# A change to a kernel

A Trainium2 kernel in raw Bass. Each change is traced through the code before it is run; then its result is given, and at the end why.

## The inputs

From the reference program:

~~~python
D_MODEL = 1024
BATCH = 1
SEQ = 512
DEPTH = 1
CHUNK = 64
N_LEFT_CHUNKS = 8
BAND = (N_LEFT_CHUNKS + 1) * CHUNK
A_HEADS = 8
A_HEAD_DIM = 64
A_WIDTH = A_HEADS * A_HEAD_DIM
REL_CLIP = 256
B_HEADS = 8
B_HEAD_DIM = 64
B_WIDTH = B_HEADS * B_HEAD_DIM
IDX_HEADS = 8
IDX_DIM = 32
TOPK_MAX = 256
Q_BLOCK = 128
ROPE_THETA = 500000.0
ROT_DIM_B = B_HEAD_DIM // 4
ROT_DIM_IDX = IDX_DIM // 4
EPS = 1e-6
NEG = -1e30
SPLIT_SIZES = (
    A_WIDTH, A_WIDTH, A_WIDTH, A_WIDTH,
    B_WIDTH, B_HEAD_DIM, B_HEAD_DIM, B_WIDTH,
    IDX_HEADS * IDX_DIM, IDX_DIM, IDX_HEADS,
    D_MODEL, D_MODEL,
)
IN_WIDTH = sum(SPLIT_SIZES)
DEPTH_2 = 2
N_MIXERS = 2
N_A_LAYERS = (DEPTH_2 + 1) // 2
N_B_LAYERS = DEPTH_2 // 2
HG_HEADS = 6
HG_KDIM = 128
HG_VDIM = 128
HG_CHUNK = 64
HG_F = HG_HEADS * HG_KDIM
HG_V = HG_HEADS * HG_VDIM
MLA_HEADS = 6
MLA_Q_LORA = 384
MLA_KV_LORA = 256
MLA_NOPE = 128
MLA_ROPE = 64
MLA_QK = MLA_NOPE + MLA_ROPE
MLA_VDIM = 128
ROPE_THETA_2 = 10000.0
MIX_W = 768
def setup_inputs(seed=0):
    out = dict(first_inputs(seed))
    for name, value in second_inputs(seed + 1).items():
        if name != "x":
            out[name + "_2"] = value
    return out
def setup_inputs(seed=0):
    import zlib
    import numpy as np
    out = dict(_drawn_inputs(seed))
    spreads = {}
    factors = {'norm_gain': 3.452,
     'b_merge': 8.0,
     'rel_bias': 5.569,
     'mix_norm_g_2': 3.402,
     'ffn_norm_g_2': 2.84,
     'mem_norm_g_2': 8.0,
     'mem_q_norm_g_2': 8.0,
     'mem_k_norm_g_2': 8.0,
     'conv_b_2': 2.913,
     'hg_lb_logits_2': 2.902,
     'hg_out_norm_g_2': 4.622,
     'mla_qa_norm_g_2': 8.0,
     'mla_kva_norm_g_2': 8.0,
     'mla_q_norm_g_2': 8.0,
     'mla_k_norm_g_2': 8.0}
    for name, (base, spread) in spreads.items():
        noise = np.random.default_rng([zlib.crc32(name.encode()), seed]).standard_normal(out[name].shape)
        drawn = base * np.exp(spread * noise) if base else spread * noise
        out[name] = __import__('jax').numpy.asarray(drawn.astype(out[name].dtype))
    for name, factor in factors.items():
        out[name] = (out[name] * factor).astype(out[name].dtype)
    return out
~~~

## The kernel

This version passes the check below. Parts that the changes do not touch are left out, as marked.

~~~python
import itertools
from contextlib import ExitStack
import numpy as np
import concourse.bass as bass
from concourse import mybir
F32 = mybir.dt.float32
F32R = mybir.dt.float32r
I32 = mybir.dt.int32
I8 = mybir.dt.int8
ALU = mybir.AluOpType
ACT = mybir.ActivationFunctionType
P = 128
TOK = 512
NT = TOK // P
D = 1024
KD = D // P
# ... lines 17 to 27 left out
HG = 6
LEVELS = [64, 32, 16, 8, 4, 2, 1]
MLH = 6
FF = 22
RING = 4
SPLIT = 2
# ... lines 34 to 43 left out
class Job:
    def __init__(self, slabs, banks, kts, empties):
        self.slabs, self.banks, self.kts, self.empties = slabs, banks, kts, empties
        self.done = slabs[-1] + 1
    def bank(self, t=0):
        return PLACE[self.banks[t]]
def plan_stream():
    jobs, emptied, place, before, n, u, at_ = {}, [], [], [], 0, 0, 0
    count = {"act": 0, "dve": 0}
    latest = {}
    def add(name, nslab, nbank, kts, who, among=(0, 1, 2, 3)):
        nonlocal n, u, at_
        jobs[name] = Job(list(range(n, n + nslab)), list(range(u, u + nbank)), kts, who)
        n += nslab
        for _ in range(nbank):
            count[who] += 1
            emptied.append((who, count[who]))
            b = among[at_ % len(among)]
            at_ = at_ % len(among) + 1
            place.append(b)
            before.append(latest.get(b))
            latest[b] = u
            u += 1
# ... lines 67 to 89 left out
    for k in range(2):
        add(f"qm0{k}", 1, 1, KD, "act")
    for k in range(HG):
        add(f"hf{k}", 1, 1, KD, "act")
    for k in range(HG):
        add(f"hq{k}", 1, 1, KD, "act")
# ... lines 96 to 102 stand in the diff
            add(f"wo{l}{k}", 1, 1, KD, "dve")
        for k in range(FF):
            add(f"ua{l}_{k}", 1, 1, KD, "dve")
            add(f"ub{l}_{k}", 1, 1, KD, "dve")
# ... lines 107 to 127 left out
    return jobs, emptied, place, before, n
JOBS, EMPTIED, PLACE, BEFORE, NSLAB = plan_stream()
NSLAB = -(-(NSLAB + SPLIT) // RING) * RING
SQB = {0: 0, 1: KD, 3: 2 * KD}
ACC = {0: 0, 1: KD - 1, 2: 2 * (KD - 1), 3: 2 * KD - 1, 4: 3 * KD - 2, 5: 3 * KD - 1, 6: 3 * KD}
XLB = {0: 0, 1: KD, 3: 3 * KD}
LATE = {4: 0, 5: KD, 6: 2 * KD}
# ... lines 135 to 141 stand in the diff
        groups[group] = (len(groups), names, m, nt)
        for a, name in enumerate(names):
            if group == "qn":
                plan[name] = (len(plan), [idx + a, idx + MLH + a // 2])
            else:
                plan[name] = (len(plan), list(range(idx + parts * a, idx + parts * a + parts)))
        idx = plan[names[-1]][1][-1] + 1
# ... lines 149 to 154 stand in the diff
TURN = (_t1, _t2, float(2 * np.pi - _t1 - _t2))
HALFTURN = 3.1415925
ROUND = 12582912.0
def build(nc, stream, xt_in, memt_in, pars, convp, consts, rope_tabs, toep, masks8, resets, cz_in, pos_in, out):
    with ExitStack() as ctx:
# ... lines 160 to 163 left out
        def bank(name):
            return ctx.enter_context(nc.psum_tensor(name, [P, TOK], F32))
        def sem(name):
            return ctx.enter_context(nc.semaphore(name))
# ... lines 168 to 177 left out
        LBC = at("LBC", [P, 6 * HG], 87)
        CW = at("CW", [P, 2, FF, 8], 88)
        SB = at("SB", [P, 2, TOK], 90)
        PB = at("PB", [P, 3, TOK], 94)
        PT = at("PT", [P, 2, TOK], 100)
        SQ = at("SQ", [P, 2, TOK], 104)
        RS = at("RS", [P, TOK], 108)
        TMP = at("TMP", [P, 2, TOK], 110)
# ... lines 186 to 195 left out
        GA = at("GA", [P, 4, TOK], A0 + 32)
        GB = at("GB", [P, 4, TOK], A0 + 40)
# ... lines 198 to 209 left out
        YAH = at("YAH", [P, 4, TOK], A0 + 0, F32R)
        YAL = at("YAL", [P, 4, TOK], A0 + 8, F32R)
        YBL = at("YBL", [P, 4, TOK], A0 + 16, F32R)
        YBH = at("YBH", [P, 4, TOK], A0 + 24, F32R)
# ... lines 214 to 218 left out
        YH = at("YH", [P, KD, TOK], A0 + 0, F32R)
        YL = at("YL", [P, KD, TOK], A0 + 16, F32R)
        HB = at("HB", [P, HG, TOK], A0 + 0)
        HKQ = at("HKQ", [P, 2 * HG, TOK], A0 + 20)
        HK, HQ = HKQ[:, 0:HG, :], HKQ[:, HG:2 * HG, :]
        HV = at("HV", [P, NT, HG * P], A0 + 44)
        HGT = at("HGT", [P, HG, TOK], A0 + 56)
# ... lines 226 to 242 left out
        CQH = at("CQH", [P, 3, TOK], A0 + 44, F32R)
        CQL = at("CQL", [P, 3, TOK], A0 + 50, F32R)
# ... lines 245 to 248 left out
        CKH = at("CKH", [P, 2, TOK], A0 + 72, F32R)
        CKL = at("CKL", [P, 2, TOK], A0 + 76, F32R)
# ... lines 251 to 254 left out
        YLM = at("YLM", [P, 2, TOK], A0 + 68, F32R)
        ROOT1 = at("ROOT1", [P, TOK], A0 + 28)
        HALF = [slice(0, DH), slice(DH, P)]
        def keys_and_queries(h, m):
            return bass.AP(tensor=HKQ[:, h, :].tensor, offset=TOK * h,
                           ap=[[2 * HG * TOK, P], [2 * m, TOK // (2 * m)], [HG * TOK + m, 2], [1, m]])
        DBS = ctx.enter_context(nc.psum_tensor("DB", [P, 4, TOK], F32))
        SC = [bank(f"SC{i}") for i in range(2)]
        TB = bank("TB")
        OB = bank("OB")
        DB = [DBS[:, i, :] for i in range(4)] + [TB[:, :]]
        RB = [TB, OB]
# ... lines 267 to 273 stand in the diff
            if idx < QN0:
                return SQ[:, idx % 2, :]
            return (SQ[:, 0, :], SQ[:, 1, :], PB[:, 0, :], PB[:, 1, :])[(idx - QN0) % 4]
        def flat(t):
            return t if len(t.shape) == 2 else t.rearrange("p o n -> p (o n)")
        def col(name, i=0):
            c = COLS[name][0] + i
            return PAR[:, c:c + 1]
        raw_in = [sem(f"raw_in{i}") for i in range(RING)]
        hi_done = sem("hi_done")
        lo_done = sem("lo_done")
        slab_used = sem("slab_used")
        act_emptied = sem("act_emptied")
        dve_emptied = sem("dve_emptied")
# ... lines 288 to 321 left out
        exp_done = sem("exp_done")
# ... lines 323 to 326 left out
        pv_done = sem("pv_done")
        o_out = sem("o_out")
        zb_used = sem("zb_used")
        za_gate = sem("za_gate")
        hs_sq = sem("hs_sq")
        hs_ss = sem("hs_ss")
        hs_std = sem("hs_std")
        hs_done = sem("hs_done")
# ... lines 335 to 337 left out
        lv_e = sem("lv_e")
        lv_x = sem("lv_x")
# ... lines 340 to 351 left out
        sin_neg = sem("sin_neg")
        dve_chain = sem("dve_chain")
        act_chain = sem("act_chain")
# ... lines 355 to 361 stand in the diff
        out_done = sem("out_done")
        OUT2 = (OB, DB[3])
        EX = (DB[2], DB[3])
        SCORE = {"ab": (SC[0], SC[1]), "m0": (SC[0], SC[1]),
                 "l": (SC[0], SC[1], TB, DB[2]), "m1": (SC[0], SC[1], TB, DB[0])}
        SHIFT = (SB[:, 0, :], SB[:, 1, :], SQ[:, 0, :], SQ[:, 1, :])
# ... lines 368 to 373 left out
        def steps_a():
            for p in range(4):
                for i in range(NT):
                    for e in range(2):
# ... lines 378 to 380 left out
                        yield dict(qk=[(QA[r, p, P * i:P * i + P], KA[r, p, 0:w])], w=w,
                                   bias=TP[:, p % 2, e, TOK - w:TOK],
                                   v=[VA[:, s, DH * h:DH * h + DH] for s in range(i + 1)],
                                   bank=OUT2[p % 2], o=OUT2[p % 2][r, P * i:P * i + P], first=(i == 0 and e == 0), last=(i == NT - 1 and e == 1),
                                   kind="a", grp=p)
        def steps_b():
            for p in range(4):
                for i in range(NT):
                    for e in range(2):
# ... lines 390 to 392 left out
                        yield dict(qk=[(QB[r, p, P * i:P * i + P], KBT[r, 0:w])], w=w,
                                   bias=CHB if i == 0 else MB[:, off:off + w],
                                   v=[VB[:, s, :] for s in range(i + 1)],
                                   bank=OUT2[p % 2], o=OUT2[p % 2][r, P * i:P * i + P], first=(i == 0 and e == 0), last=(i == NT - 1 and e == 1),
                                   kind="b", grp=p)
        def steps_m(l):
            q = QM if l == 0 else QM1
            for p in range(2):
                for i in range(NT):
                    for e in range(2):
                        r = slice(DH * e, DH * e + DH)
                        h = 2 * p + e
                        yield dict(qk=[(q[r, p, P * i:P * i + P], MKT[l][r, p, :])], w=MEM,
                                   bias=CZ[:, 0:MEM],
                                   v=[MVT[l][:, s, DH * h:DH * h + DH] for s in range(2)],
                                   bank=OB, o=OB[r, P * i:P * i + P], first=(i == 0 and e == 0), last=(i == NT - 1 and e == 1),
                                   kind=f"m{l}", grp=p)
        def steps_l():
            for j in range(0, MLH, 2):
                for i in range(NT):
                    for e in range(2):
                        h, r = j + e, HALF[e]
                        w = P * (i + 1)
                        yield dict(qk=[(QN[:, h, P * i:P * i + P], KN[:, h, 0:w]),
# ... lines 417 to 419 left out
                                   bank=OUT2[e], o=OUT2[e][:, P * i:P * i + P], first=(i == 0), last=(i == NT - 1),
                                   kind="l", grp=h)
        segments, g = {}, 0
# ... lines 423 to 435 left out
        def _(sp):
# ... lines 437 to 444 left out
            with sp.Fori(1, NSLAB // RING) as it:
                for j in range(RING):
                    sp.wait_ge(lo_done, it * RING + (j - RING + 1))
                    sp.dma_start(RAW[:, j, :], stream[bass.ds(it * RING + j, 1)].rearrange("o p n -> (o p) n")
                                 ).then_inc(raw_in[j], 16)
            for m in range(KD):
                sp.wait_ge(dve_emptied, EMPTIED[JOBS[f"dn1{m}"].banks[0]][1])
# ... lines 452 to 454 left out
        def _(pool):
            def low(j, n):
                s = j % SPLIT
                pool.wait_ge(hi_done, n + 1)
                nc.gpsimd.tensor_tensor(WL[:, s, :], RAW[:, j, :], WH[:, s, :].bitcast(F32),
                                        ALU.subtract).then_inc(lo_done, 1)
            def lows(first, end):
                a, b = -(-first // RING), end // RING
                for n in range(first, a * RING):
                    low(n % RING, n)
                with pool.Fori(a, b) as it:
                    for j in range(RING):
                        low(j, it * RING + j)
                for n in range(b * RING, end):
# ... lines 469 to 476 stand in the diff
                    e = SB[:, l % 2, :]
                    if l >= 2:
                        pool.wait_ge(lv_x, 9 * h + l - 1)
                    elif h:
                        pool.wait_ge(lv_x, 9 * h - 2 * (l == 0))
                    if l < 7:
# ... lines 483 to 486 left out
                        nc.gpsimd.tensor_tensor(ev[:, :, 1, :], bv[:, :, 1, :], ref, ALU.subtract)
                        nc.gpsimd.tensor_tensor(ev[:, :, 0, :], ref, bv[:, :, 0, :], ALU.subtract).then_inc(lv_e, 1)
                    else:
# ... lines 490 to 497 stand in the diff
        def _(pe):
            mm = nc.tensor.matmul
            def wait_empty(u):
                if BEFORE[u] is not None:
                    who, c = EMPTIED[BEFORE[u]]
                    pe.wait_ge(act_emptied if who == "act" else dve_emptied, c)
# ... lines 504 to 506 left out
            def feature_tiles(name, hi, lo, n=TOK, xready=None, inputs=None):
                job = JOBS[name]
                u = job.banks[0]
                wait_empty(u)
                o = DB[job.bank()][:, 0:n]
                for k in range(job.kts):
                    sl = job.slabs[k // 8]
                    s, c = sl % SPLIT, slice(P * (k % 8), P * (k % 8) + P)
                    if k % 8 == 0:
                        pe.wait_ge(lo_done, sl + 1)
                    if xready is not None:
                        pe.wait_ge(xl_done, xready + k + 1)
                    if inputs is not None:
                        pe.wait_ge(*inputs(k))
                    mm(o, WH[:, s, c], hi(k), start=(k == 0), stop=False)
                    mm(o, WH[:, s, c], lo(k), start=False, stop=False)
                    last = mm(o, WL[:, s, c], hi(k), start=False, stop=(k == job.kts - 1))
                    if k % 8 == 7 or k == job.kts - 1:
                        last.then_inc(slab_used, 1)
                    yield
# ... lines 527 to 574 left out
            def sum_cols(o, sq, mat, start=True, stop=True, step=None):
                m, nt = mat.shape[-1], sq.shape[-1] // P
# ... lines 577 to 591 left out
            def attention(seg, banks_read, beside=None, pieces=1):
# ... lines 593 to 595 left out
                for k in range(n + 3):
# ... lines 597 to 607 left out
                    if k >= 3:
# ... lines 609 to 613 left out
                        _, pt = flipped(pair[0])
# ... lines 615 to 617 left out
                        last.then_inc(pv_done, 1)
                    if 2 <= k < n + 2:
# ... lines 620 to 622 left out
                        tb, _ = flipped(pair[0])
# ... lines 624 to 633 left out
            def emptied(name, by=act_emptied):
                return by, EMPTIED[JOBS[name].banks[-1]][1]
            def head_sum(group, a, part=0):
                q0, names, m, nt = GROUPS[group]
                bank_, c0 = SUMS_AT[group]
                idxs = HEADS[names[a]][1]
# ... lines 640 to 646 stand in the diff
                    mat = BONES[:, 0:P:DH] if part else mat
                    sum_cols(o, sq, mat, part == 0 and a == 0, part == 1 and a == MLH - 2, 2).then_inc(hs_ss, 1)
                else:
                    sum_cols(o, sq, mat, part == 0, part == len(idxs) - 1).then_inc(hs_ss, 1)
            def head_spread(name, bank_=None):
                q = HEADS[name][0]
                pe.wait_ge(hs_bc, q + 1)
                if q >= 2 and name[:2] != "ho":
                    pe.wait_ge(hs_done, q - 1)
                group = name[:2] if name[:2] in GROUPS else name[:3] if name[:3] in GROUPS else name
                n = TOK if group[:2] == "ho" else P * GROUPS[group][3]
                src = HB[:, int(name[2]), :] if group[:2] == "ho" else RH[q % 2]
                spread(bank_ if bank_ is not None else (SC[1], OB)[q % 2], src[:, 0:n]).then_inc(hs_rb, 1)
# ... lines 660 to 709 left out
            for k in range(KD):
                feature_job(f"o1_{k}", lambda j: MH[:, j, :], lambda j: ML[:, j, :],
                            inputs=(lambda j: (zb_used, j + 1)) if k == 0 else None)
# ... lines 713 to 746 left out
            for k in range(HG):
                feature_job(f"hq{k}", xh, xl)
            pe.wait_ge(hs_done, HEADS["qm01"][0] + 1)
            attention(segments["m0"], [], itertools.chain(*(token_tiles(f"hv{k}", xh, xl, 384) for k in range(2))), 2)
            n = 0
            pe.wait_ge(*emptied("hv1"))
# ... lines 753 to 761 stand in the diff
                    if n >= 2:
                        pe.wait_ge(lv_cp, n - 1)
                    o = SC[n % 2]
# ... lines 765 to 781 left out
                    if l == 0:
                        gate = feature_tiles(f"hg{h}", xh, xl)
# ... lines 784 to 790 left out
                else:
                    pe.wait_ge(o_out, 10)
                slot = {(0, 1): 0, (1, 2): 1, (2, 3): 2, (0, 2): 3, (1, 3): 4, (0, 3): 5}
                for i in range(NT):
                    for j in range(i + 1):
# ... lines 796 to 808 stand in the diff
                for k, _ in enumerate(feature_tiles(f"ub{l}_0", xh, xl)):
                    if k == 3:
                        norm_spread(ni)
# ... lines 812 to 814 left out
                s0, u0 = ja.slabs[0], ja.banks[0]
                d0 = EMPTIED[u0 - 4][1]
                with pe.Fori(1, FF // 2) as it:
                    for j in range(4):
                        pe.wait_ge(dve_emptied, it * 4 + (d0 + j))
                        pe.wait_ge(lo_done, it * 4 + (s0 + j + 1))
# ... lines 821 to 827 left out
                        last.then_inc(slab_used, 1)
                jd = JOBS[f"dn{l}0"]
                s0, u0 = jd.slabs[0], jd.banks[0]
                d0 = EMPTIED[BEFORE[u0]][1]
                with pe.Fori(0, KD // 4) as it:
                    for j in range(4):
                        pe.wait_ge(dve_emptied, it * 4 + (d0 + j))
                        o = DB[j][:, :]
                        for k in range(FF):
# ... lines 837 to 843 left out
                            mm(o, WH[:, s, c], GL[:, k, :], start=False, stop=False)
                            last = mm(o, WL[:, s, c], GH[:, k, :], start=False, stop=(k == FF - 1))
                            if k % 8 == 7 or k == FF - 1:
# ... lines 847 to 853 stand in the diff
                if k == 3:
                    norm_spread(5)
            feature_job("cq2", xh, xl)
            for k in range(2):
                feature_job(f"ckv{k}", xh, xl)
# ... lines 859 to 867 left out
            cq, ckv = (lambda j: CQH[:, j, :], lambda j: CQL[:, j, :]), (lambda j: CKH[:, j, :], lambda j: CKL[:, j, :])
            pe.wait_ge(hs_done, HEADS["cq"][0] + 1)
# ... lines 870 to 932 left out
        def _(act):
            A = nc.scalar.activation
            split_next = [0]
# ... lines 936 to 940 left out
            def split_past(name):
                while split_next[0] < JOBS[name].done + SPLIT:
                    high(split_next[0])
                    split_next[0] += 1
            def job_ready(name):
                split_past(name)
                act.wait_ge(slab_used, JOBS[name].done)
            def evac(name, dst, func=ACT.Copy, t=0, width=TOK, **kw):
                job_ready(name)
                A(dst, DB[JOBS[name].bank(t)][:, 0:width], func, **kw).then_inc(act_emptied, 1)
# ... lines 951 to 968 left out
            def late_tile(k, dk, b, gain):
# ... lines 970 to 972 left out
                A(flat(X[:, dk, :]), DB[b][:, :], ACT.Copy).then_inc(x_back, 1)
# ... lines 974 to 976 left out
            def head_square(idx, src, n=TOK):
                if idx >= QN0 + 4:
                    act.wait_ge(hs_ss, idx - 3)
                elif idx >= QN0:
                    act.wait_ge(hs_ss, QN0)
                elif idx >= 2:
                    act.wait_ge(hs_ss, idx - 1)
                A(square_at(idx)[:, 0:n], src, ACT.Square).then_inc(hs_sq, 1)
            def group_std(group, scale, eps):
                g, names, m, nt = GROUPS[group]
                act.wait_ge(hs_ss, HEADS[names[-1]][1][-1] + 1)
                if group == "kn":
                    act.wait_ge(kn_sum, 1)
                if g >= 2:
                    act.wait_ge(hs_bc, HEADS[list(GROUPS.values())[g - 1][1][0]][0])
                bank_, c = SUMS_AT[group]
# ... lines 993 to 1001 stand in the diff
                            act.wait_ge(bm_done, g + 1)
                            if g >= 4:
                                act.wait_ge(tr_done, g // 2 - 1)
                            A(PROB[g % 4][:, 0:s["w"]], SHIFT[g % 4][:, 0:s["w"]], ACT.Exp, scale=-1.0,
                              bias=ST[:, g % 4:g % 4 + 1], accum_out=ST[:, 8 + g % 4:9 + g % 4]).then_inc(exp_done, 1)
                            if after is not None:
                                after(s)
                    if k >= 1:
                        s = seg[k - 1][0]
                        act.wait_ge(tr_done, s["g"] // 2 + 1)
                        if s["g"]:
                            act.wait_ge(pv_done, s["g"] // 2)
                        tb, pt = flipped(s)
                        A(pt, tb, ACT.Copy).then_inc(pt_done, 1)
# ... lines 1016 to 1063 left out
            def next_bias(s):
                done, at_ = divmod(s["g"] // 2 - 5, 4)
# ... lines 1066 to 1116 left out
            act.wait_ge(act_emptied, EMPTIED[JOBS["qm01"].banks[0]][1])
            for k in range(2):
                head_square(HEADS[f"qm0{k}"][1][0], QM[:, k, :])
            for k in range(HG):
# ... lines 1121 to 1125 left out
                A(HK[:, k, :], b[:, :], ACT.Sigmoid, scale=-1.0).then_inc(act_emptied, 1)
            act.wait_ge(lb_done, 1)
            for k in range(HG):
                act.wait_ge(act_emptied, EMPTIED[JOBS[f"hf{k}"].banks[0]][1])
                A(HB[:, k, :], HB[:, k, :], ACT.Ln, scale=LBC[:, 30 + k:31 + k], bias=LBC[:, 24 + k:25 + k]).then_inc(hf_ln, 1)
            for k in range(HG):
                evac(f"hq{k}", HQ[:, k, :], ACT.Silu)
            def values(k):
                for t in range(NT):
                    evac(f"hv{k}", HV[:, t, 384 * k:384 * k + 384], t=t, width=384)
# ... lines 1136 to 1148 stand in the diff
                act.wait_ge(ho_out, h + 1)
                square(h, HQ[:, h, :])
            def square(use, src):
                if use >= 2:
                    act.wait_ge(hs_ss, HEADS[f"ho{use - 2}"][1][0] + 1)
                A(TMP[:, use % 2, :], src, ACT.Square).then_inc(hs_sq, 1)
# ... lines 1155 to 1195 stand in the diff
                    late_tile(LATE[ni] + k, k, JOBS[f"wo{l}{k}"].bank(), col(f"ffn{l}", k))
                norm_std(ni)
                ja = JOBS[f"ua{l}_0"]
                s0, u0, base = ja.slabs[0], ja.banks[0], FF * l
                with act.Fori(0, FF // 2) as it:
                    for jj in range(2):
                        for e, dst in ((0, SB), (1, PB)):
                            j = 2 * jj + e
                            w = CW[:, l, bass.ds(it * 2 + jj, 1), :].rearrange("p o c -> p (o c)")
                            high(s0 + j + SPLIT, it, 4)
                            if e == 0:
                                act.wait_ge(cv_g, it * 2 + (base + 2 * l + jj + 1))
                            act.wait_ge(scaled, it * 4 + (2 * base + j + 1))
                            A(dst[:, jj, :], DB[j][:, :], ACT.Identity, scale=w[:, 4 * e + 2:4 * e + 3],
                              bias=w[:, 4 * e + 3:4 * e + 4]).then_inc(cv_i, 1)
                        act.wait_ge(dve_emptied, it * 4 + (EMPTIED[u0 + 2 * jj][1]))
                        A(PT[:, jj, :], SB[:, jj, :], ACT.Silu).then_inc(cv_s, 1)
                s0 = JOBS[f"dn{l}0"].slabs[0]
                with act.Fori(0, KD // 4) as it:
                    for j in range(12):
                        high(s0 + j + SPLIT, it, 12)
                        if l == 0 and j % 3 == 2:
                            k, g = it * 4 + (LATE[5] + j // 3), COLS["mix1"][0] + j // 3
                            late_tile(k, bass.ds(it * 4 + j // 3, 1), j // 3, PAR[:, bass.ds(it * 4 + g, 1)])
                split_next[0] = s0 + 3 * KD + SPLIT
# ... lines 1221 to 1277 left out
        def _(dve):
            V = nc.vector
            chain = [0]
            def link(ins):
                chain[0] += 1
                ins.then_inc(dve_chain, 1)
                dve.wait_ge(dve_chain, chain[0])
# ... lines 1285 to 1295 left out
            def norm(ni, srcs, halfway=None):
# ... lines 1297 to 1304 left out
                for a in range(len(srcs) + 1):
                    if a == KD and halfway is not None:
                        halfway()
                    if a < len(srcs):
                        src, gain, _ = srcs[a]
# ... lines 1310 to 1319 left out
            def split_out(hi, lo, src, signal=None):
                link(V.tensor_copy(hi, src))
                last = V.tensor_tensor(lo, src, hi.bitcast(F32), ALU.subtract)
# ... lines 1323 to 1333 left out
            def add_to_x(name, k):
# ... lines 1335 to 1338 left out
                sq = PB[:, 2, :] if k == 0 else PB[:, 1, :]
                link(V.tensor_tensor(sq, X[:, k, :], X[:, k, :], ALU.mult))
                if k:
                    last = V.tensor_tensor(PB[:, 2, :], PB[:, 2, :], sq, ALU.add)
# ... lines 1343 to 1350 left out
            def group_roots(group):
                g, names, m, nt = GROUPS[group]
                dve.wait_ge(hs_std, HEADS[names[-1]][0] + 1)
                n = m * nt * len(names)
                link(V.reciprocal(HR[:, g % 2, 0:n, 0], HR[:, g % 2, 0:n, 0]))
            def head_copy(group, a, dst=None):
                g, names, m, nt = GROUPS[group]
                q = HEADS[names[a]][0]
                if dst is None:
                    dst = RH[q % 2]
                    if q >= 2:
                        dve.wait_ge(hs_rb, q - 1)
                w = m * nt
                c = slice(w * a, w * a + w)
                if group == "qn":
                    c = slice(8 * (a // 2) + a % 2, 8 * (a // 2) + 8, 2)
                V.tensor_copy(dst[:, 0:P * nt].rearrange("p (t n) -> p t n", n=P // m),
                              HR[:, g % 2, c, :].broadcast_to([P, w, P // m])).then_inc(hs_bc, 1)
# ... lines 1369 to 1372 left out
            def group_out(s):
                dve.wait_ge(pv_done, s["g"] // 2 + 1)
                p, src = s["grp"], s["bank"][:, :]
                if s["kind"] in "ab":
                    gate, hi, lo = (GA, YAH, YAL) if s["kind"] == "a" else (GB, YBH, YBL)
# ... lines 1378 to 1381 left out
                else:
                    hi, lo, t = {"m0": (YH, YL, 6 + p), "m1": (YH1, YL1, 6 + p), "l": (YH1, YL1, p)}[s["kind"]]
                link(V.tensor_copy(hi[:, t, :], src))
                yield
                low = YLM[:, p, :] if s["kind"] == "m0" else lo[:, t, :]
# ... lines 1387 to 1393 stand in the diff
                        g = s["g"]
                        dve.wait_ge(exp_done, g + 1)
                        V.reciprocal(ST[:, 16 + g % 4:17 + g % 4], ST[:, 8 + g % 4:9 + g % 4]).then_inc(sums_done, 1)
# ... lines 1397 to 1400 left out
                for k in range(n + 4):
# ... lines 1402 to 1405 left out
                    if k < n:
                        for s in seg[k]:
# ... lines 1408 to 1411 left out
                            if g >= 4:
                                dve.wait_ge(exp_done, g - 3)
                            V.tensor_tensor_reduce(out=SHIFT[g % 4][:, 0:s["w"]], in0=s["score"][:, 0:s["w"]], in1=s["bias"],
                                                   scale=-1.0, scalar=3.0e38, op0=ALU.add, op1=ALU.min,
                                                   accum_out=ST[:, g % 4:g % 4 + 1]).then_inc(bm_done, 1)
                    if k >= 4:
                        leaving += [group_out(s) for s in seg[k - 4] if s["last"]]
                    while leaving and seg[0][0]["kind"][0] == "m" and next(leaving[0], "left") != "left":
                        pass
# ... lines 1421 to 1430 stand in the diff
            mx, lb, om = LBC[:, 18:24], LBC[:, 24:30], LBC[:, 30:36]
            link(V.tensor_tensor(mx, lg[0], lg[1], ALU.max))
            link(V.tensor_tensor(mx, mx, lg[2], ALU.max))
            for j in range(2):
                link(V.tensor_tensor(LBC[:, 6 * j:6 * j + 6], lg[j], mx, ALU.subtract))
            V.tensor_tensor(LBC[:, 12:18], lg[2], mx, ALU.subtract).then_inc(lb_e, 1)
# ... lines 1437 to 1505 left out
            for l in range(2):
                for k in range(2):
# ... lines 1508 to 1510 left out
                    V.scalar_tensor_tensor(MKT[l][:, k, :], MKT[l][:, k, :], col(f"mk{l}"), r, ALU.mult, ALU.mult).then_inc(hs_done, 1)
# ... lines 1512 to 1514 left out
            for k in range(2):
                r = head_root(f"qm0{k}")
                V.scalar_tensor_tensor(QM[:, k, :], QM[:, k, :], col("mq0"), r, ALU.mult, ALU.mult).then_inc(hs_done, 1)
            dve.wait_ge(hg_in, 32)
            dve.wait_ge(lb_done, 1)
            for k in range(HG):
                dve.wait_ge(hf_ln, k + 1)
# ... lines 1522 to 1534 stand in the diff
                V.tensor_tensor(YL[:, h, :], bank_, YH[:, h, :].bitcast(F32), ALU.subtract).then_inc(hs_done, 1)
            for h in range(HG):
                b, q_, k_ = HB[:, h, :], HQ[:, h, :], HK[:, h, :]
                def weigh(l):
                    n = 10 * h + l
                    e = EX[l % 2][:, :]
                    if l < 7:
                        dve.wait_ge(lv_x, 9 * h + l + 1)
# ... lines 1543 to 1548 left out
                    else:
                        dve.wait_ge(lv_x, 9 * h + 9)
# ... lines 1551 to 1559 left out
                def place(l):
# ... lines 1561 to 1575 left out
                    elif l == 7:
                        V.copy_predicated(PT[:, h % 2, :].rearrange("p (t n) -> p t n", t=NT),
                                          MSK[:, DH * 7:].rearrange("p (t n) -> p t n", t=1).broadcast_to([P, NT, P]),
                                          s[:, :].rearrange("p (t n) -> p t n", t=NT)).then_inc(lv_cp, 1)
                    else:
                        a, b_ = (0, 4) if l == 8 else (4, 6)
                        V.tensor_copy(AX[:, a:b_, :].rearrange("p t n -> p (t n)"), s[:, 0:P * (b_ - a)]).then_inc(lv_cp, 1)
# ... lines 1583 to 1614 stand in the diff
                    j = JOBS[f"wo{l}{k}"]
                    dve.wait_ge(slab_used, j.done)
                    V.tensor_tensor(DB[j.bank()], DB[j.bank()], X[:, k, :], ALU.add).then_inc(sum_made, 1)
                    late_low(LATE[ni] + k, k, j.bank(), col(gain, k))
                dve.wait_ge(squared, LATE[ni] + KD)
                V.tensor_copy(PB[:, 2, :], SC[1][:, :]).then_inc(acc_done, 1)
                dve.wait_ge(std_done, ni + 1)
# ... lines 1622 to 1624 left out
                s0, u0, base, c0 = ja.slabs[0], ja.banks[0], FF * l, chain[0]
                d0 = EMPTIED[u0][1]
                V.drain().then_inc(cv_g, 2)
                with dve.Fori(0, FF // 2) as it:
                    for jj in range(2):
                        pair = it * 2 + (base + jj)
                        for e, dst in ((0, SB), (1, PB)):
                            j = 2 * jj + e
                            dve.wait_ge(slab_used, it * 4 + (s0 + j + 1))
# ... lines 1634 to 1653 left out
                s0, u0 = jd.slabs[0], jd.banks[0]
# ... lines 1655 to 1768 left out
        t, slabs = tiles(w), JOBS[name].slabs
# ... lines 1770 to 1899 left out
~~~

## The check

Each version is built for the chip and then run in the instruction-level simulator with its race detector on. The run must end, and the outputs must be finite and agree with the reference within bounds. A version can fail by a data race, a semaphore race, a deadlock, NaN or inf, wrong values, a read of memory that it has not written, or a refusal by the build. The simulator fills memory that was never written with NaN and refuses most reads of bytes that still belong to an earlier tile.

## Change 1, to the kernel above

~~~diff
--- before.py
+++ after.py
@@ -96,7 +96,7 @@
     for k in range(2):
         add(f"hv{k}", 4, NT, KD, "act")
     for k in range(HG):
-        add(f"hg{k}", 1, 1, KD, "act", (0,))
+        add(f"hg{k}", 1, 1, KD, "dve", (0,))
     at_ = 0
     def ffn(l):
         for k in range(KD):
@@ -135,7 +135,8 @@
 def plan_heads():
     plan, idx, groups = {}, 0, {}
     for group, names, parts, m, nt in (("mk", [f"mk{l}{k}" for l in range(2) for k in range(2)], 1, 2, MEM // P),
-                                       ("qm0", ["qm00", "qm01"], 1, 2, NT), ("hoa", [f"ho{h}" for h in range(4)], 1, 1, NT), ("hob", ["ho4", "ho5"], 1, 1, NT),
+                                       ("qm0", ["qm00", "qm01"], 1, 2, NT), ("hoa", ["ho0", "ho1", "ho2"], 1, 1, NT),
+                                       ("hob", ["ho3", "ho4"], 1, 1, NT), ("hoc", ["ho5"], 1, 1, NT),
                                        ("cq", ["cq"], 3, 1, NT), ("ckv", ["ckv"], 2, 1, NT),
                                        ("qm1", ["qm10", "qm11"], 1, 2, NT), ("qn", [f"qn{h}" for h in range(MLH)], 2, 1, NT),
                                        ("kn", [f"kn{h}" for h in range(MLH)], 1, 1, NT)):
@@ -149,6 +150,7 @@
     return plan, groups
 HEADS, GROUPS = plan_heads()
 XTB = XLB
+SPREAD_AT = [(4, 9), (5, 3), (5, 8)]
 WO0 = [6, 7, 0, 1, 2, 3, 4, 5]
 _t1 = 6.28125
 _t2 = float(np.round((2 * np.pi - _t1) * 2 ** 20) / 2 ** 20)
@@ -267,7 +269,8 @@
         RH = [RS, SB[:, 1, :]]
         LOGIT = (SC[0], SC[1], TB, OB)
         RELU = (SB[:, 0, :], SB[:, 1, :], PB[:, 0, :], PB[:, 1, :])
-        SUMS_AT = {"mk": (SC[0], 0), "qm0": (SC[0], 16), "hoa": (TB, 16), "hob": (TB, 32), "cq": (SC[0], 0), "ckv": (SC[0], 4),
+        SUMS_AT = {"mk": (SC[0], 0), "qm0": (SC[0], 16), "hoa": (TB, 16), "hob": (TB, 32), "hoc": (TB, 40),
+                   "cq": (SC[0], 0), "ckv": (SC[0], 4),
                    "qm1": (SC[0], 8), "qn": (SC[0], 24), "kn": (SC[0], 48)}
         QN0 = HEADS["qn0"][1][0]
         def square_at(idx):
@@ -355,7 +358,7 @@
         arena_free = sem("arena_free")
         gain_done = sem("gain_done")
         cv_g = sem("cv_g")
-        hg_silu = sem("hg_silu")
+        hg_tanh = sem("hg_tanh")
         out_made = sem("out_made")
         yh_made = sem("yh_made")
         reset_ready = sem("reset_ready")
@@ -469,8 +472,9 @@
                     low(n % RING, n)
             s0 = JOBS["hg0"].slabs[0]
             lows(0, JOBS["za7"].done + SPLIT)
-            lows(JOBS["za7"].done + SPLIT, s0 + 2)
+            lows(JOBS["za7"].done + SPLIT, s0)
             pool.wait_ge(decays_ready, 1)
+            pool.wait_ge(exp_done, segments["m0"][-1][1]["g"] + 1)
             for h in range(HG):
                 b = HB[:, h, :]
                 for l in range(8):
@@ -490,8 +494,10 @@
                         bv = b.rearrange("p (n m) -> p n m", m=P)
                         nc.gpsimd.tensor_tensor(e.rearrange("p (n m) -> p n m", m=P),
                                                 bv[:, :, P - 1:P].broadcast_to([P, NT, P]), bv, ALU.subtract).then_inc(lv_e, 1)
-                    if h and l == 1:
-                        low((s0 + h + 1) % RING, s0 + h + 1)
+                    if l == 1:
+                        low((s0 + h + (h > 0)) % RING, s0 + h + (h > 0))
+                    if h == 0 and l == 4:
+                        low((s0 + 1) % RING, s0 + 1)
             lows(s0 + 7, JOBS["uv1"].done + SPLIT)
             lows(JOBS["uv1"].done + SPLIT, NSLAB)
         @block.tensor
@@ -640,7 +646,7 @@
                 c = c0 + m * nt * a
                 o, idx = bank_[:, c:c + m * nt], idxs[part]
                 mat = BONES[:, 0:P:DH] if m == 2 else ONES[:, 0:1]
-                sq = (TMP[:, a % 2, :] if group in ("hoa", "hob") else square_at(idx))[:, 0:P * nt]
+                sq = (TMP[:, int(names[a][2]) % 2, :] if group[:2] == "ho" else square_at(idx))[:, 0:P * nt]
                 pe.wait_ge(hs_sq, idx + 1)
                 if group == "qn":
                     o = bank_[:, c0 + 8 * (a // 2) + (a % 2) * (part == 0):c0 + 8 * (a // 2) + 8]
@@ -753,9 +759,11 @@
             for h in range(HG):
                 for l in range(10):
                     if h and l == 6:
-                        head_sum(*(("hoa", h - 1) if h <= 4 else ("hob", h - 5)))
-                    if h == HG - 1 and l in (2, 5, 8):
-                        a = (l - 2) // 3
+                        if h == 4:
+                            pe.wait_ge(hs_std, HEADS["ho2"][0] + 1)
+                        head_sum(*(("hoa", h - 1) if h <= 3 else ("hob", h - 4)))
+                    if (h, l) in SPREAD_AT:
+                        a = SPREAD_AT.index((h, l))
                         if a:
                             pe.wait_ge(hs_done, HEADS[f"ho{a - 1}"][0] + 1)
                         head_spread(f"ho{a}", DB[1])
@@ -796,13 +804,26 @@
                         a = PT[:, h % 2, P * i:P * i + P] if j == i else AX[:, slot[j, i], :]
                         last = mm(OB[:, P * i:P * i + P], HV[:, j, P * h:P * h + P], a, start=(j == 0), stop=(j == i))
                 last.then_inc(ho_mm, 1)
-            pe.wait_ge(hs_done, HEADS["ho2"][0] + 1)
-            head_spread("ho3", DB[1])
-            head_sum("hob", 1)
-            head_spread("ho4", DB[2])
-            head_spread("ho5", DB[3])
-            def tail(l, hi, lo, ni, inputs):
-                for k in range(KD):
+            def output_ready(j):
+                return (hs_done, HEADS[f"ho{WO0[j]}"][0] + 1) if WO0[j] < HG else (o_out, WO0[j] + 3)
+            first, second = (feature_tiles(f"wo0{k}", lambda j: YH[:, WO0[j], :],
+                                           lambda j: YL[:, WO0[j], :] if WO0[j] < HG else YLM[:, WO0[j] - HG, :],
+                                           inputs=output_ready) for k in range(2))
+            for _ in range(2):
+                next(first)
+            head_spread("ho3", DB[2])
+            head_spread("ho4", DB[3])
+            for _ in range(3):
+                next(first)
+            pe.wait_ge(hs_std, HEADS["ho4"][0] + 1)
+            head_sum("hoc", 0)
+            for _ in range(5):
+                next(second)
+            head_spread("ho5", SC[0])
+            for _ in itertools.chain(first, second):
+                pass
+            def tail(l, hi, lo, ni, inputs, jobs=range(KD)):
+                for k in jobs:
                     feature_job(f"wo{l}{k}", hi, lo, inputs=inputs if k == 0 else None)
                 feature_job(f"ua{l}_0", xh, xl, inputs=lambda j: emptied(f"wo{l}{j}", dve_emptied))
                 norm_sum(ni)
@@ -847,7 +868,7 @@
                                 last.then_inc(slab_used, 1)
                 pe.drain().then_inc(arena_free, 1)
             tail(0, lambda j: YH[:, WO0[j], :], lambda j: YL[:, WO0[j], :] if WO0[j] < HG else YLM[:, WO0[j] - HG, :], 4,
-                 lambda j: (hs_done, HEADS[f"ho{WO0[j]}"][0] + 1) if WO0[j] < HG else (o_out, WO0[j] + 3))
+                 None, range(2, KD))
             feature_job("cq0", xh, xl, inputs=lambda j: emptied(f"dn0{j}", dve_emptied))
             norm_sum(5)
             for k, _ in enumerate(feature_tiles("cq1", xh, xl)):
@@ -993,9 +1014,11 @@
                 n = m * nt * len(names)
                 A(HR[:, g % 2, 0:n, 0], HR[:, g % 2, 0:n, 0] if group == "kn" else bank_[:, c:c + n], ACT.Sqrt, scale=scale,
                   bias=col("eps", eps)).then_inc(hs_std, len(names))
-            def attention(seg, after=None):
+            def attention(seg, after=None, ending=None):
                 n = len(seg)
                 for k in range(n + 1):
+                    if k == n and ending is not None:
+                        ending()
                     if k < n:
                         for s in seg[k]:
                             g = s["g"]
@@ -1136,13 +1159,19 @@
             def next_slab(s):
                 k = s["g"] // 2 - segments["m0"][0][0]["g"] // 2
                 if s["g"] % 2 and k >= 2:
-                    while split_next[0] <= JOBS["hv0"].slabs[0] + k:
+                    while split_next[0] <= JOBS["hv0"].slabs[0] + k + (k == 7):
                         high(split_next[0])
                         split_next[0] += 1
                 if s["g"] % 2 and k == 5:
                     values(0)
-            attention(segments["m0"], next_slab)
-            values(1)
+            def values_and_first_level():
+                act.wait_ge(slab_used, JOBS["hv1"].done)
+                for t in range(NT):
+                    A(HV[:, t, 384:768], DB[JOBS["hv1"].bank(t)][:, 0:384], ACT.Copy).then_inc(act_emptied, 1)
+                act.wait_ge(act_emptied, EMPTIED[JOBS["hv1"].banks[-1]][1])
+                act.wait_ge(lv_e, 1)
+                A(EX[0][:, :], SB[:, 0, :], ACT.Exp).then_inc(lv_x, 1)
+            attention(segments["m0"], next_slab, values_and_first_level)
             def head_out(h):
                 act.wait_ge(ho_mm, h + 1)
                 A(HQ[:, h, :], OB[:, :], ACT.Copy).then_inc(ho_out, 1)
@@ -1155,41 +1184,37 @@
             def output_high(h, bank_):
                 act.wait_ge(out_made, h + 1)
                 A(YH[:, h, :], bank_, ACT.Copy).then_inc(yh_made, 1)
-            def gates_done(a, b):
-                act.wait_ge(act_emptied, EMPTIED[JOBS[f"hg{b - 1}"].banks[0]][1])
-                A(HGT[:, a:b, :], HGT[:, a:b, :], ACT.Silu).then_inc(hg_silu, 1)
-            act.wait_ge(act_emptied, EMPTIED[JOBS["hv1"].banks[-1]][1])
             for h in range(HG):
-                for l in range(7):
+                for l in range(h == 0, 7):
                     act.wait_ge(lv_e, 8 * h + l + 1)
                     if l >= 2:
                         act.wait_ge(lv_w, 10 * h + l - 1)
                     elif h:
                         act.wait_ge(lv_w, 10 * h - 3 + 2 * l)
                     A(EX[l % 2][:, :], SB[:, l % 2, :], ACT.Exp).then_inc(lv_x, 1)
+                    if h == 0 and l == 3:
+                        split_past("hv1")
                     if h and l == 3:
                         head_out(h - 1)
-                    if h == HG - 1 and l == 5:
-                        output_high(0, DB[1])
+                    if h == 4 and l == 1:
+                        group_std("hoa", 1.0 / P, 0)
+                    if h == HG - 1 and l in (2, 6):
+                        output_high(l // 4, DB[1])
                 if h >= 2:
                     act.wait_ge(lv_w, 10 * (h - 1))
                 act.wait_ge(lv_e, 8 * h + 8)
                 A(SQ[:, h % 2, :], HB[:, h, :], ACT.Exp).then_inc(lv_x, 1)
                 act.wait_ge(lv_w, 10 * h + 6)
                 A(EX[1][:, :], SB[:, 1, :], ACT.Exp).then_inc(lv_x, 1)
-                if h == HG - 1:
-                    output_high(1, DB[1])
-                evac(f"hg{h}", HGT[:, h, :])
-                if h == 4:
-                    group_std("hoa", 1.0 / P, 0)
-                    gates_done(0, 4)
+                job_ready(f"hg{h}")
+                A(HGT[:, h, :], DB[JOBS[f"hg{h}"].bank()], ACT.Tanh, scale=0.5).then_inc(hg_tanh, 1)
+            group_std("hob", 1.0 / P, 0)
             output_high(2, DB[1])
-            gates_done(4, 6)
             head_out(HG - 1)
-            output_high(3, DB[1])
-            group_std("hob", 1.0 / P, 0)
-            output_high(4, DB[2])
-            output_high(5, DB[3])
+            group_std("hoc", 1.0 / P, 0)
+            output_high(3, DB[2])
+            output_high(4, DB[3])
+            output_high(5, SC[0][:, :])
             def tail(l, ni):
                 for k in range(KD):
                     split_past(f"wo{l}{k}")
@@ -1387,7 +1412,7 @@
                 V.tensor_tensor(low, src, hi[:, t, :].bitcast(F32), ALU.subtract).then_inc(o_out, 1)
                 if src is not s["bank"]:
                     dve.wait_ge(o_out, s["group"] + 1)
-            def attention(seg, beside=None):
+            def attention(seg, beside=None, keep=False):
                 n, leaving = len(seg), []
                 def normalise(pair):
                     for s in pair:
@@ -1421,10 +1446,11 @@
                     for _ in range(6 if seg[0][0]["kind"] == "l" else 2):
                         if leaving and next(leaving[0], "left") == "left":
                             leaving.pop(0)
-                for group in leaving:
+                for group in () if keep else leaving:
                     for _ in group:
                         pass
                 dve.wait_ge(tr_done, seg[-1][0]["g"] // 2 + 1)
+                return itertools.chain(*leaving)
             x_norm(0, "norm_gain")
             c0 = COLS["lb"][0]
             lg = [PAR[:, c0 + HG * j:c0 + HG * j + HG] for j in range(3)]
@@ -1522,13 +1548,18 @@
                 link(V.tensor_scalar(HK[:, k, :], HK[:, k, :], LBC[:, 18 + k:19 + k], None, ALU.mult))
                 link(V.tensor_tensor_scan(HB[:, k, :], RESET[:, :], HB[:, k, :], 0.0, ALU.mult, ALU.add))
             link(V.tensor_copy(MSK[:, :], MSKI[:, :]))
-            attention(segments["m0"])
-            V.memset(PT[:, :, :], 0.0)
+            link(V.memset(PT[:, 1, :], 0.0))
+            link(V.tensor_scalar(LBC[:, 0:1], col("onorm"), 0.5, None, ALU.mult))
             V.drain().then_inc(decays_ready, 1)
+            memory_out = attention(segments["m0"], keep=True)
+            def gate(h):
+                dve.wait_ge(hg_tanh, h + 1)
+                V.scalar_tensor_tensor(HGT[:, h, :], HGT[:, h, :], 1.0, DB[JOBS[f"hg{h}"].bank()], ALU.add, ALU.mult
+                                       ).then_inc(dve_emptied, 1)
             def output_made(h, bank_):
                 dve.wait_ge(hs_rb, HEADS[f"ho{h}"][0] + 1)
-                link(V.scalar_tensor_tensor(bank_, HQ[:, h, :], col("onorm"), bank_, ALU.mult, ALU.mult))
-                dve.wait_ge(hg_silu, 1 + (h >= 4))
+                link(V.scalar_tensor_tensor(bank_, HQ[:, h, :], LBC[:, 0:1], bank_, ALU.mult, ALU.mult))
+                dve.wait_ge(dve_emptied, EMPTIED[JOBS[f"hg{h}"].banks[0]][1])
                 V.tensor_tensor(bank_, bank_, HGT[:, h, :], ALU.mult).then_inc(out_made, 1)
             def output_low(h, bank_):
                 dve.wait_ge(yh_made, h + 1)
@@ -1583,32 +1614,42 @@
                 for t in range(10):
                     if 1 <= t <= 8:
                         weigh(t - 1)
+                    if h == 0 and t == 2:
+                        dve.wait_ge(pv_done, segments["m0"][-1][0]["g"] // 2 + 1)
+                        link(V.memset(PT[:, 0, :], 0.0))
                     if t >= 2:
                         place(t - 2)
+                    if h == 0 and t == 4:
+                        for _ in memory_out:
+                            pass
+                    if h and t == 1:
+                        gate(h - 1)
+                    if h == 4 and t == 8:
+                        group_roots("hoa")
+                        for a in range(3):
+                            head_copy("hoa", a, HB[:, a, :])
                     if h == HG - 1:
-                        if t == 3:
-                            group_roots("hoa")
-                            for a in range(4):
-                                head_copy("hoa", a, HB[:, a, :])
-                        elif t in (4, 7):
-                            output_made((t - 4) // 3, DB[1])
-                        elif t in (6, 9):
-                            output_low((t - 6) // 3, DB[1])
+                        if t in (2, 5):
+                            output_made(t // 3, DB[1])
+                        elif t in (3, 7):
+                            output_low(t // 4, DB[1])
                 place(8)
                 if h == HG - 1:
                     output_made(2, DB[1])
                 place(9)
-                if h == HG - 1:
-                    output_low(2, DB[1])
-            output_made(3, DB[1])
-            output_low(3, DB[1])
             group_roots("hob")
             for a in range(2):
-                head_copy("hob", a, HB[:, 4 + a, :])
-            output_made(4, DB[2])
-            output_made(5, DB[3])
-            output_low(4, DB[2])
-            output_low(5, DB[3])
+                head_copy("hob", a, HB[:, 3 + a, :])
+            gate(HG - 1)
+            output_low(2, DB[1])
+            output_made(3, DB[2])
+            output_made(4, DB[3])
+            output_low(3, DB[2])
+            output_low(4, DB[3])
+            group_roots("hoc")
+            head_copy("hoc", 0, HB[:, 5, :])
+            output_made(5, SC[0][:, :])
+            output_low(5, SC[0][:, :])
             def tail(l, ni, gain):
                 link(V.memset(SC[1][:, :], 0.0))
                 for k in range(KD):
~~~

### Trace

1. Hunks in order.
 - `plan_stream`: the `hg` banks pass from "act" to "dve" in `EMPTIED`, still PSUM bank DB[0].
 - `plan_heads`: `hoa` becomes ho0-2, `hob` ho3-4, and `hoc` ho5 is new. Group indices shift by one from `cq` on.
 - `SPREAD_AT` is new, and `SUMS_AT` gains `hoc` at TB column 40.
 - `hg_silu` becomes `hg_tanh`.
 - Pool: the `lows` ranges, a new wait on `exp_done`, and the slots of the `hg` lows.
 - PE: the square pick, `head_sum` places, spreads, the wo00/wo01 generators, and `tail` with `jobs`.
 - ACT: `ending`, `values_and_first_level`, tanh gates, group order.
 - DVE: `keep`, PT memsets moved, `gate`, `output_made` and the group order.

2. Slab counts. Old Pool: `lows(..., s0+2)`, then for h=1..5 slab s0+h+1, so s0+2..s0+6, then `lows(s0+7)`. New: h=0,l=1 gives s0; h=0,l=4 gives s0+1; h=1..5 gives s0+2..s0+6. All seven are covered once and in order. The slot argument is `j % RING`, with `s = j % SPLIT`, and RING is a multiple of SPLIT, so WL slots agree.

3. ACT highs. `split_past("hv1")` now occurs at h=0,l=3, and reaches JOBS["hv1"].done + 2 = s0+2, so highs s0 and s0+1 are issued by then. Does Pool wait for high s0 too early? Pool at h=0,l=1 waits `hi_done >= s0+1`. hv0 starts at s0-8, so `next_slab` at k=7 goes while split_next <= s0-8+8 = s0, issuing s0. segments["m0"] has 2*4*2=16 steps in pairs, so k runs 0..7 and k=7 exists. `high(s0)` follows in the attention queue before `ending`. A high for s0 reuses WH slot s0%2, last used by s0-2 in hv1. Its wait lies in left-out lines, presumably `slab_used` s0-1. hv0 and hv1 are `beside` tiles of PE attention, so PE must finish slab s0-2 while ACT is at step 7; ACT has not yet issued the last pt copy (k=8).

4. Does PE reach slab s0-2 without ACT's last copy? PE's attention runs pieces=2 per k from k=2 on, in 9 of its n+3=11 steps, so up to 18 pieces. Each token tile job has 4 slabs; the yields of `token_tiles` are left out. With the old bound at k=7, slab s0-1 was issued, needing s0-3 used; now s0-2 must be used. hv1's matmuls also wait on emptied banks of hv0, which `values(0)` supplies at k=5. If a slab takes 2 pieces, hv0's 4 slabs need 8 pieces and hv1 through s0-2 needs 14: PE k=8 (7 steps of 2, from k=2). PE k=8 needs tr and pv for pairs the ACT has given by step k=6. Spacing therefore suffices on that reading; the yield granularity is not printed.

5. `ending` runs when k==n, before the last pt copy. It waits for `slab_used` at hv1.done, so PE must finish all of hv1 before pt 7 is copied. PE step for pv of pair 7 is k=10 (k>=3 uses k-3), and that of pair 6 is k=9. pair 6's copy is done in ACT's k=7. With 16 pieces done by PE k=9, hv1 is finished before the pv of pair 7. If leftovers were drained only after the loop, a hang would follow; the pieces=2 figure, 9 steps and 8 slabs make that unlikely.

6. `ending` also waits `lv_e >= 1`, which Pool gives after `decays_ready` and `exp_done >= last g + 1`. ACT has issued every exp by k==n. `decays_ready` on DVE is now signalled before attention m0, so it is not blocked. Pool h=0,l=0 has no `lv_x` wait: it writes SB[:,0,:], while SHIFT slots 0,1 are SB. The last exps read SHIFT; `exp_done` of the last g orders all of them, since ScalarE is FIFO and completion is counted. RH[1] is SB[:,1,:], last read by the qm0 spread, consumed before by `hs_done`. Fine.

7. EX[0] is DB[2]: is it free in `ending`? hv0 uses four banks and hv1 four, presumably DB[0..3] each; the code waits `act_emptied` of hv1's last bank before writing DB[2], so hv1's copies are done. The old code waited likewise. Does m0 use DB[2] or DB[3]? SCORE m0 uses SC; `flipped` for m0 is left out but may use TB and PT or others; o is OB. DVE at h=0 weighs EX[0] after `lv_x` 1; `lv_w` and out destinations are left out. Queue order on DVE: weigh after attention m0 returns, which waits for `tr_done`. Good.

8. PT: `flipped` writes PT or a similar buffer in m0. DVE zeroes PT[:,1,:] before attention, so the pt of m0 must lie outside PT[:,1,:], and PT[:,0,:] is zeroed at t==2 after `pv_done` of the last pair. So pt apparently uses PT[:,0,:] for m. Last pair index g//2+1 is the full count. The pt copies for pair 7 precede pv. Consistent with a single slot and the printed ACT wait `pv_done >= g//2`, which demands the previous pv be done: a single pt buffer. That supports PT[:,0,:].

9. `memory_out` is drained at h=0,t==4. It reads OB (bank of m0), and `group_out` writes YH, YLM. PE for h=0 writes OB after `o_out >= 10` (printed in `else: pe.wait_ge(o_out, 10)`). Groups: 4 a, 4 b, 2 m = 10. Good. YH tiles 6,7 at A0+0 + 12..16 KB units: does that overlap HB (A0+0, six TOK tiles, 12 units)? YH[6] and YH[7] are units 12-16, HB ends at 12. The `leaving` loop in `attention` for kind m drains the first group inside. PE's place of level 0 scores uses SC[n%2] after m0 attention; SC bank for h=0,l=0 is read by the last score reduction before. Is there a TB collision? `flipped` may read TB; `head_sum` writes TB only at h>=1, after its `hs_sq` wait, which follows ACT's last pt copy. RB fine.

10. Deadlock at h=0: DVE t=2 waits `pv_done`, which needs ACT's last pt copy after `ending`. `ending` needs nothing from DVE beyond earlier work. ACT then starts l=1 with `lv_e` 2. Pool l=1 has no wait at h=0; it lows s0, needing high s0, issued. Pool l=2 waits `lv_x` 1. l=4: low s0+1 needs `high(s0+1)`, issued at ACT l=3 after its exp; that needs slab s0-1 used. At ACT l=3, lv_e 4 from Pool l=3, before low s0+1. Closed. Pool's low s0 waits on `hi_done` alone.

11. hg emptied. PE `feature_tiles("hg{h}")` waits `dve_emptied` of the preceding hg. DVE `gate(h-1)` at t==1 of h: waits `hg_tanh` h. ACT's tanh for h-1 is after its final EX. PE interleaves hg{h} in l loop only from l=0 (`if l == 0: gate = ...`), and `next` would block until gate(h-1) at DVE t=1, which follows weigh(0), needing `lv_x`. ACT at h, l=0 needs `lv_w 10h-3`, DVE's weigh(6) of the head before; no cycle. The `count` order of dve remains monotone: hg gates precede wo evacuations, and earlier DVE-emptied jobs precede both.

12. Gate arithmetic: tanh(0.5x)+1 times x equals 2*silu; LBC[:,0:1] holds 0.5*onorm. LBC[:,0:18] holds exponentials for lb; used earlier only, with 18.. and 24.. used later. DB[0] as PSUM input and HGT in SBUF gives one PSUM input: legal. `output_made` has HQ SBUF and bank_ PSUM: legal. HGT writes of ACT are read after `hg_tanh`.

13. Head sums. ACT's `square(use)` waits on ho{use-2}; PE sums h-1 at (h,6): ho0..2 at h=1..3, hob 0 at h=4, hob 1 at h=5. hoc at the end after `head_out(5)`. The wait at h==4 on `hs_std` of ho2 (index+1; group_std increments by 3) is satisfied by ACT `group_std("hoa")` at h=4,l=1. It reads TB in order; ho2's sum is at h=3,l=6 and done earlier. PE (4,6) blocks till ACT's (4,1): `lv_e` only plus `lv_w`. `group_std` waits `hs_bc` of group qm0's copies: done. For hob g-1 = hoa: `hs_bc` >= HEADS["qm0..."]? It waits HEADS[list[g-1] first name][0], meaning copies up to the group g-2. Fine; for hoc it needs copies before hob's start, hoa's at DVE (4,8).

14. `hoc` sits at HR slot g%2, same as hoa: reads finished by that wait. Groups after: `cq` g=5, so its `hs_bc` bound is hoc's index. Satisfied. SUMS_AT TB columns 16..28, 32..40, 40..44 are disjoint; TB is a bank shared between PE `hoc` sum and ACT's read of hob, which PE waits (`hs_std` ho4). TB in DB as index 4? `wo0` jobs do not place at bank 4; `among` default 0..3.

15. Spreads into HB tiles and DB[1]. `head_copy("hoa")` at h=4,t=8 writes HB[0..2]; Pool is past h=2, ordered through `lv_x`/`lv_e`; ACT SQ Exp read of HB[h] likewise. hob writes HB[3..4] after place(9) of h=5. (4,9) PE spread a=0 waits `hs_bc` ho0. DVE (4,8) heads need no PE item beyond place(6). OK. Head (5,3): waits `hs_done` ho0, which is DVE output_low at t=3 in h=5 (t//4=0). It comes after place(1), needing PE levels 0,1. Good. output_made(0) t=2, output_high(0) at ACT l=2 after its exp; DVE t=3 weighs level 2 first: available. PE (5,8) waits output_low(1) at t=7, place(5). ACT l=6 output_high(1): `out_made` 2 at t=5. ACT l=6 exp needs lv_w 10h+5 (weigh 4). Then DVE t=7 weigh(6) has lv_x. Closed. YH[0] at A0+0 versus HB[0]: same bytes. YH[:,0,:] overwrites HB[:,0,:], after spread ho0 read, ordered through hs_rb, out_made. YL at A0+16..32, HKQ at A0+20: YL[0] spans 16-18, YL[2] 20-22 is HK[0], dead. YL[5] 26-28 HK[3], dead.

16. Is EX bank DB[3] or DB[2] in use when `head_spread("ho3", DB[2])` is issued? EX[0] last level l=6 weigh; PE's wo00 generator runs first in a bank by PLACE; at_=0 after hg gives DB[0] for wo00, DB[1] for wo01. DB[0]: waits gate 5. wo00 k=0,1 use WO0 6,7: o_out 9,10. ho3 spread waits `hs_bc` from DVE after place(9). Then DB[2], DB[3] free by DVE order: place(9) follows weigh(8). wo00 next three (ho0,1,2) need output_low(2), preceding nothing PE-bound. ACT output_high(2) comes after group_std("hob"), whose sum PE made at (5,6). Good. Then hoc sum needs head_out(5) square. Then `next(second)` into DB[1]: `wait_empty` BEFORE[wo01] is the last user of DB[1], an hv1 act bank, so emptied long ago, yet DB[1] carries ho2's spread. PE's write follows first's k=4 wait on `hs_done` ho2 (output_low(2)), the last DB[1] reader. Closed.

17. Slab deadlock: PE interleaves first (slab w) at 5 tiles then second (slab w+1) while first's slab is unfinished. SPLIT=2 holds both slabs: WH/WL slots for w and w+1 are distinct. Slab w = s0+6, w+1 = s0+7. ACT high(w+1) must be issued: `split_past(hg5)` reaches done+2 = s0+8, so both issued. Pool low(s0+7) comes after the loop. `slab_used` order: first finishes first in the chain. Of the heads, second's five tiles need ho0-ho2 only. Then `head_spread("ho5", SC[0])` waits `hs_bc` from DVE after output_low(4), which needs output_high(3),(4) and spreads ho3, ho4: issued. ACT order: head_out, hoc std, highs 3, 4, 5. Closed. SC[0]: last read by place(8), before.

18. Condition `q>=2 and name[:2] != "ho"` skips. For `cq`, hs_done at q-1 includes all ho. Name slice: "hoa" is `group[:2]=="ho"`; `names[a][2]` is the digit, parity matching `use%2`. In head_spread the `GROUPS[group]` lookup is unused for ho. `sum_cols` start flags for hoc clear only has_written bits. In tail(0) with jobs 2..7, `inputs` None; the wo00/wo01 waits covered all heads on the same engine. ACT `tail` still evacuates all k.

19. The riskiest accesses are PT/PB reuse around the early memset and EX[0]. PE reading SC for h=0 levels needs weighed data through `lv_w`, so it runs after DVE's attention. The first Exp into DB[2] comes before the final `tr` copy; PE could collide only if `flipped` for m0 used DB[2], and `flipped` is left out; `m0` allots only SC, while `m1` allots DB[0] for scores. All printed orders close, so the forecast is a pass, with the unseen `flipped` and token-tile pacing as residual risk.

Verdict before the run: it passes the check (chance of passing: 69 in 100).

### Result

The version passed the check. It also gave the right result on a Trainium2 chip.

## Why change 1 passed

A near version failed with a data race:

~~~text
PsumBankConflict: PSUM bank conflict (core 0): PE WRITE(TB) and the earlier Activation READ(TB) both use PSUM bank 6, partitions 0-31, and nothing orders them: the earlier instruction is Activation instruction #475 and engine PE is only synchronized with Activation instructions through #474.
Prior Instruction I-8219 : ACT Activation out=[dt.float32@HR_68_set:[[48, 128], [1, 12]]] in=[dt.float32@TB_set+16:[[512, 128], [1, 12]], dt.float32@PAR_57_set+113:[[116, 128], [1, 1]], 0.0078125, 0] func=ActivationFunctionType.Sqrt  update:S[hs_std]+=3
[cut]
~~~

From that version to this one:

~~~diff
--- before.py
+++ after.py
@@ -760,4 +760,6 @@
                 for l in range(10):
                     if h and l == 6:
+                        if h == 4:
+                            pe.wait_ge(hs_std, HEADS["ho2"][0] + 1)
                         head_sum(*(("hoa", h - 1) if h <= 3 else ("hob", h - 4)))
                     if (h, l) in SPREAD_AT:
@@ -814,4 +816,5 @@
             for _ in range(3):
                 next(first)
+            pe.wait_ge(hs_std, HEADS["ho4"][0] + 1)
             head_sum("hoc", 0)
             for _ in range(5):
@@ -1194,5 +1197,5 @@
                     if h and l == 3:
                         head_out(h - 1)
-                    if h == 4 and l == 5:
+                    if h == 4 and l == 1:
                         group_std("hoa", 1.0 / P, 0)
                     if h == HG - 1 and l in (2, 6):
~~~

The easiest place to break is PSUM bank TB. `SUMS_AT` puts "hoa", "hob" and "hoc" in that one bank, at columns 16, 32 and 40. ACT's `group_std("hoa", ...)` reads columns 16 to 27 at `h == 4 and l == 1`, while PE's sum for ho3 (hob, part 0) is written at (4, 6).

The columns are disjoint, but the PSUM page says that two engines on one bank and quadrant collide even at disjoint columns. The message applies the same rule: "both use PSUM bank 6, partitions 0-31".

What orders the pair is `pe.wait_ge(hs_std, HEADS["ho2"][0] + 1)`. ho2 is head 8, so the wait is for 9, which is 4 for mk, 2 for qm0 and the 3 that hoa's Sqrt adds. The second wait, on ho4, is for 11 and comes before the hoc sum, which follows ACT's read of hob.

The near version lacked both waits. Its message shows ACT's Sqrt on TB+16, 12 columns wide, with `hs_std` += 3: this is hoa. The PE write is named only as WRITE(TB); likely it is the ho3 sum. PE was synchronized only through instruction #474, one short of the Sqrt, #475.

The near version read hoa at (4, 5); the passing one reads at (4, 1). In ACT's queue the move puts the Sqrt ahead of the Exps of levels 2 to 5, so it may help to order the hoa pair too. The run does not separate it from the waits, which state the order outright.

The trace in hindsight. The forecast was right. Step 13 decided it, with step 14: PE waits on `hs_std` for ho2 before the ho3 sum and for ho4 before the hoc sum.

Step 9 is false: "`memory_out` is drained at h=0,t==4". For kind m the printed `while leaving` loop exhausts each group inside `attention`; the last is appended at k = 11 and finished there, so nothing is left for t == 4.

Step 18 is false: "hs_done at q-1 includes all ho". For cq, q is 12 and the wait is for 11, which reaches ho4; ho5 is the twelfth.

Three details are false as well. Step 13 says that hoa's `group_std` waits for qm0's copies; g is 2, so the bound is the index of qm00, which is 4, and it covers mk's copies alone. Step 16 names weigh(8), but `if 1 <= t <= 8` with `weigh(t - 1)` runs levels 0 to 7. Step 19 speaks of PE reading SC; PE writes SC, as `o = SC[n % 2]` shows, and cannot read PSUM.

Steps 3, 4, 5, 7, 8 and 19 rested on left-out lines or guesses: the `high` wait, the yields of `token_tiles`, hv bank places, `flipped`. The run settles that none of these failed.

To carry over. When sums are regrouped so that a new group's matmul writes a PSUM bank near another engine's read of an earlier group, check for a wait that covers that read, even where the columns are disjoint.
